# A change to a kernel

A Trainium2 kernel in raw Bass. Each change is traced through the code before it is run; then its result is given, and at the end why.

## The inputs

From the reference program:

~~~python
D_MODEL = 1024
BATCH = 1
SEQ = 256
DEPTH = 2
GRID_W = 64
CTX_LEN = 256
N_MIXERS = 3
N_MOD = 9
D_FF = 2816
MACARON_W = 0.5
NORM_EPS = 1e-6
NEG_INF = -1e9
DA_HEADS = 8
DA_HEAD_DIM = 64
DA_Q_BLOCK = 128
ROPE_BASE = 10000.0
ROPE_PAIRS = DA_HEAD_DIM // 4
NA_HEADS = 16
NA_HEAD_DIM = D_MODEL // NA_HEADS
NA_ROWS = 8
NA_COLS = 16
RW_HEAD = 64
RW_HEADS = D_MODEL // RW_HEAD
RW_DECAY_LORA = 64
RW_AAA_LORA = 64
RW_GATE_LORA = 160
RW_LN_EPS = 64e-5
HEAD_DIM = 64
N_EVEN = (DEPTH + 1) // 2
N_ODD = DEPTH // 2
D_FF_2 = ((8 * D_MODEL // 3 + 255) // 256) * 256
POOL_WINDOWS = (2, 4, 8, 16)
POOL_GROUPS = len(POOL_WINDOWS)
POOL_WIDTH = D_MODEL // 4
POOL_GC = POOL_WIDTH // POOL_GROUPS
ATTN_Q_HEADS = (3 * D_MODEL // 4) // HEAD_DIM
ATTN_KV_HEADS = ATTN_Q_HEADS // 3
GQA_GROUP = ATTN_Q_HEADS // ATTN_KV_HEADS
WINDOW = 128
ATTN_BLOCK = 128
ROPE_THETA = 10000.0
EVEN_IN = POOL_WIDTH + (ATTN_Q_HEADS + 2 * ATTN_KV_HEADS) * HEAD_DIM
CONV_CH = D_MODEL // 2
def setup_inputs(seed=0):
    out = dict(first_inputs(seed))
    for name, value in second_inputs(seed + 1).items():
        if name != "x":
            out[name + "_2"] = value
    return out
def setup_inputs(seed=0):
    import zlib
    import numpy as np
    out = dict(_drawn_inputs(seed))
    spreads = {}
    factors = {'na_rpb': 4.749,
     'ev_sink_2': 8.0,
     'cv_dw_b_2': 7.066,
     'cv_ln_g_2': 4.908,
     'cv_ln_b_2': 28.35,
     'ssm_conv_b_2': 3.985,
     'ssm_D_2': 6.189,
     'ssm_norm_w_2': 5.143}
    for name, (base, spread) in spreads.items():
        noise = np.random.default_rng([zlib.crc32(name.encode()), seed]).standard_normal(out[name].shape)
        drawn = base * np.exp(spread * noise) if base else spread * noise
        out[name] = jnp.asarray(drawn.astype(out[name].dtype))
    for name, factor in factors.items():
        out[name] = (out[name] * factor).astype(out[name].dtype)
    return out
~~~

## The kernel

This version passes the check below. Parts that the changes do not touch are left out, as marked.

~~~python
from contextlib import ExitStack
import numpy as np
import concourse.bass as bass
from concourse import mybir
F32 = mybir.dt.float32
F32R = mybir.dt.float32r
BF16 = mybir.dt.bfloat16
ACT = mybir.ActivationFunctionType
ALU = mybir.AluOpType
AX_X = mybir.AxisListType.X
P = 128
D = 1024
KT = D // P
SEQ = 256
# ... lines 15 to 26 left out
CONV_K = 31
# ... lines 28 to 108 left out
def build_program(nc, t, out):
    plan = weight_plan()
    slot_cols, first, count_of, source = [], {}, {}, []
    for name, src, row, n, cols in plan:
        first[name], count_of[name] = len(slot_cols), n
# ... lines 114 to 120 left out
    for n, (g, layer, m, kt, conds) in enumerate(ada):
# ... lines 122 to 124 left out
    with ExitStack() as ctx:
# ... lines 126 to 134 left out
        def sem(name):
            return ctx.enter_context(nc.semaphore(name))
# ... lines 137 to 148 left out
        v_cols = xn[:].rearrange("p (k q) -> p k q", q=P)
        junk = place("squares_unread", [P, D], BF16)
        par = place("params", [P, n_columns], F32)
        A = place("pre_scale", [P, 6, 2, KT], F32)
        B = place("pre_shift", [P, 6, 2, KT], F32)
# ... lines 154 to 198 left out
        w_used = sem("w_used")
# ... lines 200 to 221 left out
        post_root = sem("post_root")
        post_inverse = sem("post_inverse")
        y_taken = sem("y_taken")
        h_ready = sem("h_ready")
        pre_summed = sem("pre_summed")
        pre_mean = sem("pre_mean")
        pre_root = sem("pre_root")
        pre_inverse = sem("pre_inverse")
        xn_ready = sem("xn_ready")
        xn_turned = sem("xn_turned")
        v_ready = sem("v_ready")
        uhi_ready = sem("uhi_ready")
        u_ready = sem("u_ready")
        out_done = sem("out_done")
        chain = {"dve": 0, "act": 0, "table": 0}
        def link(eng, ins):
            which, s = ("dve", dve_step) if eng is nc.vector else ("act", act_step)
            chain[which] += 1
            ins.then_inc(s, 1)
            eng.wait_ge(s, chain[which])
        def load_table(func):
            n = chain["table"]
# ... lines 244 to 247 left out
        begins = {s: first[f"in{s}x" if s in FFNS else f"in{s}"] for s in range(5, 12)}
# ... lines 249 to 255 left out
        def load_slot(sp, g):
# ... lines 257 to 259 left out
            src, row = source[g]
            sp.dma_start(raw[:, g % RING, 0:n], t[src][row]).then_inc(raw_landed[g % RING], 16)
# ... lines 262 to 268 left out
        def make_high(g):
            act = nc.scalar
            act.wait_ge(raw_landed[g % RING], 16 * (g // RING + 1))
            if g in lead_of:
                name = next(m for m, _, _, n, _ in plan if m.startswith("out") and first[m] + n == g - lead_of[g])
                act.wait_ge(w_used, first[name])
            elif ring_pos[g] >= RING:
                act.wait_ge(w_used, in_ring[ring_pos[g] - RING] + 1)
            n = slot_cols[g]
            act.activation(w_high(g)[:, 0:n], raw[:, g % RING, 0:n], ACT.Copy).then_inc(w_hi_ready, 1)
# ... lines 279 to 351 left out
        def sum_ada(n):
# ... lines 353 to 358 left out
            for i, c in enumerate(conds):
                if before + i:
                    dve.wait_ge(ada_used, before + i)
                dve.tensor_tensor_reduce(ada_terms[:], ada_w[:, ada_slot(n)], cond[:, c], 1.0, 0.0, ALU.mult,
                                         ALU.add, mod_sum[:, layer * N_MOD + m, c, kt:kt + 1]).then_inc(ada_used, 1)
            if kt == KT - 1:
                take_mod(layer, m, conds, n)
        def take_mod(layer, m, conds, n):
# ... lines 367 to 369 left out
            bias = pcol("ada_b", lm * KT, (lm + 1) * KT)
# ... lines 371 to 383 left out
        def await_pre_mod(eng, s, c):
            layer, m = s // 3, 3 * (s % 3)
            eng.wait_ge(pre_mod_ready, 1 + max(n for n, (l, k, cs) in enumerate(pre_mods)
                                               if l == layer and k in (m, m + 1) and c in cs))
# ... lines 388 to 418 left out
        def await_y(eng, s, c, tt):
            if tt == 0:
                eng.wait_ge(y_first_done, PASSES.index((s, c)) + 1)
            else:
                name = f"out{s}{'xc'[c]}"
                eng.wait_ge(w_used, first[name] + count_of[name])
        HALF = [slice(0, 512), slice(512, D)]
        def post_event(s, c, tt):
            return 2 * PASSES.index((s, c)) + tt
        def pre_event(s, c, tt):
            return 2 * PRES.index((s, c)) + tt
        def double(s):
            return s >= 6 and s % 3 != 1
        def post_square(s, c, tt, half, wait_taken=False):
# ... lines 433 to 451 left out
        def post_average(s, c, tt):
# ... lines 453 to 455 left out
            dve.tensor_scalar(post_col[:, 2, p:p + 1], post_col[:, 0, p:p + 1], post_col[:, 1, p:p + 1],
                              (4.0 if double(s) else 1.0) * EPS, ALU.add, ALU.add).then_inc(post_mean, 1)
# ... lines 458 to 498 left out
        def stat_dve(s, c, tt):
# ... lines 500 to 502 left out
            dve.tensor_scalar(pre_col[:, 2, e:e + 1], pre_col[:, 0, e:e + 1], pre_col[:, 1, e:e + 1], EPS, ALU.add,
                              ALU.add).then_inc(pre_mean, 1)
            dve.wait_ge(pre_root, e + 1)
            dve.reciprocal(pre_col[:, 4, e:e + 1], pre_col[:, 3, e:e + 1]).then_inc(pre_inverse, 1)
            if e > 1:
                if PRES[(e - 1) // 2][0] < 6:
                    dve.wait_ge(u_ready, 2 * e)
                else:
                    dve.wait_ge(xn_turned, 2 * e)
# ... lines 512 to 514 left out
            for half in range(2):
                dst, src = normed(e)[:, HALF[half]], h[:, 2 * c + tt, HALF[half]]
                if s < 6:
                    ins = dve.tensor_scalar(dst, src, pre_col[:, 4, e:e + 1], None, ALU.mult)
                else:
                    ins = dve.scalar_tensor_tensor(dst, src, pre_col[:, 4, e:e + 1], pre_gain[:, HALF[half]], ALU.mult,
                                                   ALU.mult)
                ins.then_inc(xn_ready, 1)
        def first_stat_dve(tt):
            dve = nc.vector
            e = pre_event(0, 0, tt)
            dve.wait_ge(pre_summed, 2 * e + 2)
            dve.tensor_scalar(pre_col[:, 2, e:e + 1], pre_col[:, 0, e:e + 1], pre_col[:, 1, e:e + 1], EPS, ALU.add,
                              ALU.add).then_inc(pre_mean, 1)
            dve.wait_ge(pre_root, e + 1)
            dve.reciprocal(pre_col[:, 4, e:e + 1], pre_col[:, 3, e:e + 1]).then_inc(pre_inverse, 1)
        def first_normed_act(tt):
            act = nc.scalar
            e = pre_event(0, 0, tt)
            act.wait_ge(pre_inverse, e + 1)
            for half in range(2):
                act.activation(normed(e)[:, HALF[half]], h[:, tt, HALF[half]], ACT.Identity,
                               scale=pre_col[:, 4, e:e + 1]).then_inc(xn_ready, 1)
        def normed(e):
            return t1 if e == 1 else xn
        def turn_pe(s, c, tt):
            pe = nc.tensor
            e = pre_event(s, c, tt)
            for half in range(2):
# ... lines 544 to 548 left out
                ins.then_inc(xn_turned, 1)
        def turned(s, c, tt, half):
            return u_pair(s, c, tt)[:, half].rearrange("p (k q) -> p k q", q=P)
        def part_act(s, c, tt):
            act = nc.scalar
            e = pre_event(s, c, tt)
            cols = slice(tt * P, (tt + 1) * P)
            for half in range(2):
                kts = slice(4 * half, 4 * half + 4)
# ... lines 558 to 576 stand in the diff
                src = v_cols[:, kts] if s < 6 else turned(s, c, tt, half)
                dve.tensor_tensor(u[:, c, 1, kts, cols], src, u[:, c, 0, kts, cols].bitcast(F32), ALU.subtract)\
                    .then_inc(u_ready, 1)
        def first_cols(tt):
            return normed(tt)[:].rearrange("p (k q) -> p k q", q=P)
        def first_part_act(half):
            act = nc.scalar
            act.wait_ge(xn_turned, half + 1)
            act.wait_ge(first_mod_ready, half + 1)
            for k in range(4):
                kt = 4 * half + k
                ins = act.activation(first_cols(0)[:, kt], turned(0, 0, 0, half)[:, k], ACT.Identity,
                                     scale=A[:, 0, 0, kt:kt + 1], bias=B[:, 0, 0, kt:kt + 1])
            ins.then_inc(v_ready, 1)
            act.wait_ge(v_ready, 2 * half + 2)
            for tt in range(2):
                act.activation(u[:, 0, 0, 4 * half:4 * half + 4, tt * P:(tt + 1) * P],
                               first_cols(tt)[:, 4 * half:4 * half + 4], ACT.Copy).then_inc(uhi_ready, 1)
        def first_shift_dve(half):
            dve = nc.vector
            dve.wait_ge(xn_turned, 2 + half + 1)
            dve.wait_ge(first_mod_ready, half + 1)
            for k in range(4):
                kt = 4 * half + k
                ins = dve.tensor_scalar(first_cols(1)[:, kt], turned(0, 0, 1, half)[:, k], A[:, 0, 0, kt:kt + 1],
                                        B[:, 0, 0, kt:kt + 1], ALU.mult, ALU.add)
            ins.then_inc(v_ready, 1)
# ... lines 604 to 610 left out
        def await_u(eng, s, c, tt):
            eng.wait_ge(u_ready, 2 * pre_event(s, c, tt) + 2)
# ... lines 613 to 646 left out
        def ffn_in_pe(s, c):
            pe = nc.tensor
            g0, b0 = first[f"in{s}{'xc'[c]}"], gates_before(s, c)
            def half_of(f, half, tt):
# ... lines 651 to 665 left out
                ps, hi, lo = bank[gate_in(s, c, f, tt)], w_high(g), w_rest(g)
                kts = [(4 * half + k, slice(k * 512, (k + 1) * 512)) for k in range(4)]
                if f == 0 and exposed(s):
                    pe.wait_ge(uhi_ready, 2 * pre_event(s, c, tt) + half + 1)
# ... lines 670 to 672 left out
                    pe.wait_ge(u_ready, 2 * pre_event(s, c, tt) + half + 1)
# ... lines 674 to 681 left out
                if tt == 1:
                    ins.then_inc(w_used, 1)
                elif half == 1:
                    ins.then_inc(in_first_done, 1)
            def half_by_feature(f, half):
# ... lines 687 to 700 left out
                ps = [bank[b] for b in gate_banks(s, c, f)]
# ... lines 702 to 714 left out
                ins.then_inc(w_used, 1)
# ... lines 716 to 738 left out
        def turn_gate(s, c, f):
# ... lines 740 to 745 left out
            ps = gate_bank(s, c, f)
# ... lines 747 to 757 left out
        def gate_copy(s, c, f, part):
# ... lines 759 to 764 left out
            else:
                act.wait_ge(w_used, slot_in(s, c, f, 1) + 1)
# ... lines 767 to 804 left out
        def silu_act(s, c, f, tt):
# ... lines 806 to 809 left out
            else:
                act.wait_ge(w_used, slot_in(s, c, f, 1) + 1)
# ... lines 812 to 823 left out
        def ghi_act(s, c, f):
# ... lines 825 to 827 left out
            if by_token(s, c, f):
                act.wait_ge(gate_turned, turns_before(s, c, f) + 1)
                act.activation(to.rearrange("p a n -> p (a n)"), gate_bank(s, c, f), ACT.Copy).then_inc(ghi_done, 1)
            else:
                act.wait_ge(gate_done, 2 * n + 2)
                act.activation(to, gt[:, f % 2], ACT.Copy).then_inc(ghi_done, 1)
# ... lines 834 to 879 left out
        def ffn_out_pe(s, c):
# ... lines 881 to 895 left out
            def after(j):
# ... lines 897 to 1048 left out
        proj_taken = sem("proj_taken")
# ... lines 1050 to 1078 left out
        class Projection:
# ... lines 1080 to 1094 left out
            def bank_of(self, c, m):
                if c in self.aside:
                    return self.aside[c][m]
                return bank[2 * (self.group[c] % 2) + m]
# ... lines 1099 to 1104 left out
            def pe_chunk(self, c, tiles=(0, 1)):
# ... lines 1106 to 1109 left out
                for m in tiles:
# ... lines 1111 to 1120 left out
                    elif self.free_at(c, m) is not None and not self.filled[c]:
                        pe.wait_ge(proj_taken, self.free_at(c, m))
                    if self.group[c] == 1 and m == 0 and not self.filled[c]:
                        pe.wait_ge(y_taken, 4 * PASSES.index((self.s - 1, 1 if self.s < 5 else 0)) + 4)
                    if kind == "t":
# ... lines 1126 to 1130 left out
                        if m == 1:
                            ins.then_inc(w_used, 1)
                        continue
                    for k in range(KT):
                        if kind == "f":
                            cols = slice(k * CHUNK + m * P, k * CHUNK + (m + 1) * P)
                            w_hi, w_lo = w_high(g)[:, cols], w_rest(g)[:, cols]
                            if who == "b":
                                ps = self.bank_of(c, m).rearrange("p (a n) -> p a n", a=2)
# ... lines 1140 to 1148 left out
                    if m == 1:
                        ins.then_inc(w_used, 1)
# ... lines 1151 to 1213 left out
        class Attention:
            LEAST, SUM, INVERSE, LEAST_CTX = 0, 1, 2, 2
# ... lines 1216 to 1231 left out
            def turned(self, i, j, kt):
                if self.copies == 2:
                    return bank[5 + j][:, kt * P:(kt + 1) * P]
                return bank[5 + i % 2][:, j * SEQ + kt * P:j * SEQ + (kt + 1) * P]
# ... lines 1236 to 1247 left out
            def pe(self):
                pe = nc.tensor
                n = len(self.items)
                for i in range(2, n + 3):
# ... lines 1252 to 1276 left out
                    if self.after:
                        self.after["pe"](i)
            def exponentials(self, i):
# ... lines 1280 to 1282 left out
                for j in range(2):
                    act.wait_ge(att_least, 2 * (self.n0 + i) + j + 1)
                    act.activation(self.exps(i)[:, j], self.scores(i)[:, j, 0:self.keys], ACT.Exp, scale=-1.0,
                                   bias=self.col(self.LEAST, i, j), accum_out=self.col(self.SUM, i, j))\
                        .then_inc(att_exp, 1)
                if self.sinks:
                    for j in range(2):
                        head = self.items[i]["head"] + j
                        act.activation(sink_e[:, 2 * i + j:2 * i + j + 1], pcol("sink", head, head + 1), ACT.Exp,
                                       bias=self.col(self.LEAST, i, j)).then_inc(att_sum, 1)
            def act(self):
                act = nc.scalar
                n = len(self.items)
                nk = self.keys // P
                for i in range(2, n + 3):
                    if 2 <= i < n + 2:
# ... lines 1299 to 1302 left out
                        if self.copies == 2:
                            for j in range(2):
                                act.activation(attn_pt[:, t_ % 2, j], bank[5 + j].rearrange("p (k q) -> p k q", q=P),
                                               ACT.Copy).then_inc(att_pt, 1)
                        else:
                            act.activation(attn_pt[:, t_ % 2, :, 0:nk],
                                           bank[5 + t_ % 2].rearrange("p (j k q) -> p j k q", j=2, q=P), ACT.Copy)\
                                .then_inc(att_pt, 1)
                    if i < n:
                        self.exponentials(i)
                    if i >= 3:
# ... lines 1314 to 1319 stand in the diff
                dve.wait_ge(att_scored, self.n0 + i + 1)
                scores = self.scores(i)
                if not self.sinks:
                    link(dve, dve.tensor_reduce(self.col(self.LEAST_CTX, i, at=32), scores[:, :, SEQ:self.keys],
                                                AX_X, ALU.min))
                for j in range(2):
                    least = minus_sink[:, it["head"] + j:it["head"] + j + 1] if self.sinks else \
                        self.col(self.LEAST_CTX, i, j, at=32)
                    part = scores[:, j, 0:SEQ]
                    dve.tensor_tensor_reduce(part, part, it["bias"][j], 1.0, least, ALU.add, ALU.min,
                                             self.col(self.LEAST, i, j)).then_inc(att_least, 1)
            def dve(self):
                dve = nc.vector
                n = len(self.items)
                for i in range(1, n + 4):
                    if 2 <= i < n:
                        self.least(i)
                    if 1 <= i <= n:
                        t_ = i - 1
                        dve.wait_ge(att_exp, 2 * (self.n0 + t_ + 1))
                        if self.sinks:
                            dve.wait_ge(att_sum, self.s0 + 2 * t_ + 2)
                            link(dve, dve.tensor_tensor(self.col(self.SUM, t_), self.col(self.SUM, t_),
                                                        sink_e[:, 2 * t_:2 * t_ + 2], ALU.add))
# ... lines 1344 to 1348 left out
                    if i >= 4:
                        t_, it = i - 4, self.items[i - 4]
# ... lines 1351 to 1353 left out
                    if self.after:
                        self.after["dve"](i)
# ... lines 1356 to 1364 left out
        def shift_act(r0, t_, ps, scale):
            act = nc.scalar
            if t_ >= 4:
                act.wait_ge(rope_done, r0 + t_ - 3)
            for q in range(4):
                to, of = slice(32 * q, 32 * q + 32), slice(32 * (q ^ 1), 32 * (q ^ 1) + 32)
                ins = act.activation(shifted[to, t_ % 4], ps[of, 0:SEQ], ACT.Copy, scale=scale)
            return ins
        def rope_dve(r0, t_, m, src, cos, sin, taken):
            dve = nc.vector
            dve.wait_ge(proj_taken, taken)
            if t_:
                dve.wait_ge(rope_done, r0 + t_)
            link(dve, dve.tensor_tensor(ta[:, 0, 0:SEQ], src[:, m, 0:SEQ], cos, ALU.mult))
            link(dve, dve.tensor_tensor(ta[:, 1, 0:SEQ], shifted[:, t_ % 4], sin, ALU.mult))
            dve.tensor_tensor(src[:, m, 0:SEQ], ta[:, 0, 0:SEQ], ta[:, 1, 0:SEQ], ALU.add).then_inc(rope_done, 1)
        class DiffAttention:
            def __init__(self, s=1):
# ... lines 1383 to 1397 left out
                items = []
# ... lines 1399 to 1413 left out
            def pe(self, pe):
                for c in range(14):
                    mixer_chunk_pe(self.proj, 1, c)
                pe.wait_ge(proj_taken, self.proj.base + 24)
                self.score(0)
                self.proj.pe_chunk(14)
                pe.wait_ge(proj_taken, self.proj.base + 28)
# ... lines 1421 to 1423 left out
            def out(self, pe):
# ... lines 1425 to 1430 left out
                def after(j):
                    if j == 0:
                        turn_pe(2, 0, 0)
                out_pe(1, 0, tokens(self.ohi, 0), tokens(self.olo, 0),
                       ready=lambda k, tt: pe.wait_ge(self.sem["rest"], k + 1), after=turn_last)
                out_pe(1, 1, tokens(self.ohi, 1), tokens(self.olo, 1), after=after,
                       between=lambda: turn_pe(2, 0, 1))
            def act(self, act):
                g0 = self.proj.g0
                for c in range(16):
# ... lines 1441 to 1449 left out
                    act.wait_ge(w_used, g0 + c + 1)
                    for m in range(2):
                        e, ps = 2 * c + m, self.proj.bank_of(c, m)
                        if 4 <= c < 12:
                            scale = 0.125 if e < 16 else 1.0
                            act.activation(self.qk[:, e - 8], ps, ACT.Copy, scale=scale)
                            ins = shift_act(self.r0, e - 8, ps, scale)
                            ins.then_inc(proj_taken, 1)
                        elif c % 2:
                            v = self.v[:, m if c < 4 else 2 + m, c % 4 // 2 * 512:(c % 4 // 2 + 1) * 512]
                            act.activation(v, ps, ACT.Copy).then_inc(proj_taken, 2)
# ... lines 1461 to 1468 left out
            def dve(self, dve):
# ... lines 1470 to 1491 left out
                dve.wait_ge(w_used, g0 + 16)
# ... lines 1493 to 1499 left out
            MINUS_MAX, SUM, REST = 0, 1, 2
# ... lines 1501 to 1519 left out
            def score(self, i):
                pe, S = nc.tensor, self.sem
                it = self.items[i]
                if i % 4 == 0:
                    pe.wait_ge(rope_done, self.r0 + KT + i // 4 + 1)
# ... lines 1525 to 1529 left out
            def exponentials(self, i):
# ... lines 1531 to 1535 left out
                for j in range(2):
                    m = 2 * i + j
                    act.activation(self.e[:, m % 4, 0:keys], self.scores(i)[:, j, 0:keys], ACT.Exp,
                                   bias=attn_cols[:, self.MINUS_MAX, m:m + 1],
# ... lines 1540 to 1555 left out
            def attend_pe(self):
                pe, S = nc.tensor, self.sem
                n = len(self.items)
                for i in range(2, n + 3):
                    if i < n:
                        self.score(i)
                    if i == 3:
                        pe.wait_ge(proj_taken, self.proj.base + self.proj.n)
# ... lines 1564 to 1566 left out
                    if 2 <= i < n + 2:
# ... lines 1568 to 1574 left out
                        ins.then_inc(S["turned"], 1)
# ... lines 1576 to 1579 left out
            def attend_act(self):
                act, S = nc.scalar, self.sem
                n = len(self.items)
                for i in range(2, n + 3):
                    if 2 <= i < n + 2:
                        t_ = i - 2
                        nk = self.items[t_]["keys"] // P
                        act.wait_ge(S["turned"], t_ + 1)
                        if t_ >= 2:
                            act.wait_ge(S["pv"], t_ - 1)
                        act.activation(attn_pt1[:, t_ % 2, 0:nk],
                                       bank[6][:, 0:nk * P].rearrange("p (k q) -> p k q", q=P),
                                       ACT.Copy).then_inc(S["copied"], 1)
# ... lines 1593 to 1608 left out
            def attend_dve(self):
                dve, S = nc.vector, self.sem
                n = len(self.items)
                for i in range(1, n + 2):
                    if 2 <= i < n:
                        self.largest(i)
                    if 1 <= i <= n:
# ... lines 1616 to 1622 left out
                        if t_ >= 2:
                            dve.wait_ge(S["turned"], t_ - 1)
                        e = self.e[:, self.maps_of(t_), 0:keys]
                        dve.scalar_tensor_tensor(attn_p[:, t_ % 2, 0:keys], e[:, 1], self.ratio(t_), e[:, 0], ALU.mult,
                                                 ALU.add).then_inc(S["probs"], 1)
# ... lines 1628 to 1635 left out
            def mean(self, n):
# ... lines 1637 to 1640 left out
                dve.scalar_tensor_tensor(self.of_batch(n, "mean"), self.of_batch(n, "mean"), EPS,
                                         self.of_batch(n, "square"), ALU.mult, ALU.add).then_inc(S["mean"], 1)
# ... lines 1643 to 1650 left out
            def scale(self, hh):
# ... lines 1652 to 1676 left out
        class Neighbourhood:
            def __init__(self, s=4):
# ... lines 1679 to 1691 left out
                items = []
# ... lines 1693 to 1703 left out
            def banks_taken_pe(self, i):
                if i in (2, 3):
                    nc.tensor.wait_ge(proj_taken, self.proj.base + 26 + 2 * i)
            def loads(self, sp):
                sp.dma_start(self.bias[:].rearrange("p a b -> p (a b)"), t["na_bias"]).then_inc(const_landed, 16)
# ... lines 1709 to 1714 left out
            def pe(self, pe):
                for c in range(14):
                    mixer_chunk_pe(self.proj, 4, c)
                pe.wait_ge(proj_taken, self.proj.base + 26)
                self.att.score(0)
                self.proj.pe_chunk(14)
                pe.wait_ge(proj_taken, self.proj.base + 28)
# ... lines 1722 to 1724 left out
            def out(self, pe):
                out_pe(4, 0, lambda k, tt: self.ohi[:, k, tt * P:(tt + 1) * P],
                       lambda k, tt: self.olo[:, k, tt * P:(tt + 1) * P],
                       ready=lambda k, tt: pe.wait_ge(att_rest, self.att.n0 + 2 * k + 2))
            def act(self, act):
                g0 = self.proj.g0
                for c in range(16):
# ... lines 1732 to 1740 left out
                    act.wait_ge(w_used, g0 + c + 1)
                    for m in range(2):
                        e, ps = 2 * c + m, self.proj.bank_of(c, m)
                        if c < 4 or 8 <= c < 12:
                            if c % 2:
                                v = self.v[:, m if c < 4 else 2 + m, c % 4 // 2 * 512:(c % 4 // 2 + 1) * 512]
                                act.activation(v, ps, ACT.Copy).then_inc(proj_taken, 2)
                        elif c >= 12:
                            act.activation(self.q[:, e - 24], ps[:, 0:SEQ], ACT.Copy, scale=-0.125)\
                                .then_inc(proj_taken, 1)
                        else:
                            act.activation(self.k[:, e - 8], ps, ACT.Copy).then_inc(proj_taken, 1)
# ... lines 1753 to 1755 left out
            def dve(self, dve):
                for c in range(16):
# ... lines 1758 to 1766 left out
                    if c >= 14:
                        self.att.least(c - 14)
                self.att.dve()
        class Even:
            def __init__(self, s=7):
# ... lines 1772 to 1783 left out
                self.r0 = total["rope"]
# ... lines 1785 to 1788 left out
                items = []
                for n in range(0, EV_QH, 2):
                    kvs = [EV_HEADS[n + j] // 3 for j in range(2)]
                    assert [kv % 2 for kv in kvs] == [0, 1]
                    for qt in range(2):
                        cols = slice(qt * P, (qt + 1) * P)
                        items.append({
                            "q": [self.q[heads_in(j), 2 + n // 2, cols] for j in range(2)],
                            "k": [self.q[heads_in(j), kvs[j] // 2, :] for j in range(2)],
                            "bias": [self.const_tile[:, qt * SEQ:(qt + 1) * SEQ]] * 2, "head": n,
# ... lines 1799 to 1815 stand in the diff
                sp.dma_start(self.rope[:], t["rope2"]).then_inc(const_landed, 16)
                sp.dma_start(self.pw[:], t["pool_w"]).then_inc(const_landed, 16)
            def pool(self, pool):
                pass
            def pe(self, pe):
                self.proj.pe_chunk(0, (0,))
                self.proj.pe_chunk(1, (0,))
                turn_pe(7, 0, 1)
                self.proj.pe_chunk(0, (1,))
                self.proj.pe_chunk(1, (1,))
                for c in range(1, 5):
                    if c > 1:
                        self.proj.pe_chunk(c)
                    if c == 2:
                        pe.wait_ge(const_landed, 16 * self.const)
                        pe.wait_ge(proj_taken, self.proj.base + 4)
# ... lines 1832 to 1846 left out
                pe.wait_ge(proj_taken, self.proj.base + 6)
                self.att.score(0)
                self.proj.pe_chunk(5, (0,))
                pe.wait_ge(proj_taken, self.proj.base + 8)
                self.att.score(1)
                self.proj.pe_chunk(5, (1,))
                pe.wait_ge(self.done, 4)
                self.att.pe()
            def out(self, pe):
                out_pe(7, 0, lambda k, tt: self.ohi[:, k, tt * P:(tt + 1) * P],
                       lambda k, tt: self.olo[:, k, tt * P:(tt + 1) * P],
                       ready=lambda k, tt: pe.wait_ge(att_rest, self.att.n0 + 2 * max(k - 1, 1)))
            def act(self, act):
                g0 = self.proj.g0
                load_table(ACT.Exp)
                for c in range(6):
                    highs(g0 + c + LEAD)
                    if c == 5:
                        self.att.exponentials(0)
                        self.att.exponentials(1)
                    act.wait_ge(w_used, g0 + c + 1)
                    for m in range(2):
# ... lines 1869 to 1879 stand in the diff
                            act.activation(self.pooled[:, n], bank[6 + n][:, 0:SEQ], ACT.Copy).then_inc(self.taken, 1)
                    if c == 3:
                        act.wait_ge(self.mixed, 3)
                        for n in range(2):
                            act.activation(self.ohi[:, n], bank[4 + n][:, 0:SEQ], ACT.Copy,
                                           scale=pcol("pool_scale", n, n + 1)).then_inc(self.taken, 1)
                self.att.act()
            def dve(self, dve):
                g0 = self.proj.g0
                for c in range(6):
# ... lines 1890 to 1893 left out
                    if c == 5:
                        self.att.least(0)
                        rests(g0 + 4 + LEAD)
                        self.att.least(1)
                    if c >= 3:
                        for t_ in (2 * c - 6, 2 * c - 5):
                            rope_dve(self.r0, t_, t_, self.q, self.rope[:, 0:SEQ], self.rope[:, SEQ:],
# ... lines 1901 to 1907 left out
                self.att.dve()
# ... lines 1909 to 1911 left out
        def attention_setup_dve(dve):
            lam_init = 0.8 - 0.6
            lv = pcol("lam").rearrange("p (a d) -> p a d", d=HD)
            link(dve, dve.tensor_tensor_reduce(ta[:, 0, 0:HD], lv[:, 0], lv[:, 1], 1.0, 0.0, ALU.mult, ALU.add,
                                               small[:, 1:2]))
            dve.tensor_tensor_reduce(ta[:, 1, 0:HD], lv[:, 2], lv[:, 3], 1.0, 0.0, ALU.mult, ALU.add,
# ... lines 1918 to 1920 left out
            link(dve, dve.tensor_scalar(minus_lam, small[:, 3:4], -lam_init, None, ALU.add))
# ... lines 1922 to 1927 left out
        class Odd:
# ... lines 1929 to 1978 left out
            def release(self, e):
                if e < 4:
                    return self.sem["glu_tokens"], e + 1
                return (self.sem["glu"], e // 2 + 1) if e < 8 else (proj_taken, self.base + e - 8 + 1)
            def first_pe(self, pe, c, tt, kts):
# ... lines 1984 to 1993 left out
                if kts[-1] == KT - 1:
                    ins.then_inc(w_used if tt else self.sem["half_chunk"], 1)
# ... lines 1996 to 2006 left out
            def dve_tap(self, dve, j):
# ... lines 2008 to 2010 left out
                w, src = pcol("dw_w", n * CONV_K + k, n * CONV_K + k + 1), self.gp[:, n, k:k + SEQ]
# ... lines 2012 to 2017 left out
            def pool_tap(self, pool, n, k):
                S = self.sem
                w, src = pcol("dw_w", n * CONV_K + k, n * CONV_K + k + 1), self.gp[:, n, k:k + SEQ]
                count = (n - 2) * CONV_K + k
                if k == 0:
                    pool.tensor_scalar(self.g[:, n], src, w, pcol("dw_b", n, n + 1), ALU.mult, ALU.add)                        .then_inc(S["glu_pool"], 1)
# ... lines 2024 to 2028 left out
                else:
                    if count >= 2:
                        pool.wait_ge(S["glu_pool"], count - 1)
                    pool.tensor_scalar(tb[:, k % 2, 0:SEQ], src, w, None, ALU.mult).then_inc(S["pool_tap"], 1)
# ... lines 2033 to 2035 left out
                pool.tensor_tensor(self.g[:, n], self.g[:, n], term, ALU.add).then_inc(S["glu_pool"], 1)
            def product(self, act, p):
# ... lines 2038 to 2042 left out
                w, src = pcol("dw_w", n * CONV_K + k, n * CONV_K + k + 1), self.gp[:, n, k:k + SEQ]
                act.activation(self.prod[:, p % 8], src, ACT.Identity, scale=w).then_inc(S["product"], 1)
            def pool(self, pool):
                S = self.sem
                pool.wait_ge(w_used, self.proj.g0)
# ... lines 2048 to 2067 left out
            def conv(self, dve, p):
                S = self.sem
                dve.wait_ge(S["conv_first"], 2 * p + 2)
                for k in range(1, 4):
                    for idx in (2 * p, 2 * p + 1):
                        step = 6 * p + 2 * (k - 1) + idx % 2
                        w, src = pcol("cw", idx * 4 + k, idx * 4 + k + 1), self.xp[:, idx, k:k + SEQ]
                        if k > 1:
                            dve.wait_ge(S["conv"], step - 1)
                        dve.scalar_tensor_tensor(self.x[:, idx] if k == 3 else self.conv_sum(idx), src, w,
                                                 self.conv_sum(idx), ALU.mult, ALU.add).then_inc(S["conv"], 1)
            def act(self, act):
# ... lines 2080 to 2084 left out
                for c in range(17):
                    highs(g0 + c + LEAD)
                    if c == 15:
                        act.wait_ge(S["cum_ready"], 1)
                        act.activation(self.cum[:], bank[7][:], ACT.Copy).then_inc(S["cum_high"], 1)
                    if 6 <= c < 14:
                        for idx in (2 * c - 12, 2 * c - 11):
                            act.wait_ge(proj_taken, self.base + 2 + idx + 1)
                            if idx >= 6:
                                act.wait_ge(S["conv"], 6 * (idx // 2 - 2))
                            act.activation(self.conv_sum(idx), self.xp[:, idx, 0:SEQ], ACT.Identity,
                                           scale=pcol("cw", idx * 4, idx * 4 + 1),
                                           bias=pcol("cb", idx, idx + 1)).then_inc(S["conv_first"], 1)
# ... lines 2098 to 2100 left out
                    if c < 2:
                        for tt in range(2):
                            if tt:
                                act.wait_ge(w_used, g0 + c + 1)
# ... lines 2105 to 2109 left out
                    act.wait_ge(w_used, g0 + c + 1)
# ... lines 2111 to 2115 left out
                    elif c == 4:
                        for m in range(2):
                            act.activation(self.dt[:, 0, 32 * m:32 * m + 32], bank[m][:, 0:2 * SSM_H], ACT.Copy)\
                                .then_inc(proj_taken, 1)
                    else:
                        for m in range(2):
# ... lines 2122 to 2128 left out
                            ins.then_inc(proj_taken, 1)
                    if c == 6:
                        act.wait_ge(S["dt_exp"], 1)
                        act.activation(self.dt[:, 1], self.dt[:, 1], ACT.Exp, scale=-1.0).then_inc(S["dt_exp"], 1)
# ... lines 2133 to 2137 left out
                    if c == 9:
                        act.wait_ge(const_landed, 16 * self.const)
                        act.activation(self.eye[:], ident[:], ACT.Copy).then_inc(S["tables"], 1)
                        act.activation(self.cut[:, 0:2].rearrange("p b n -> p (b n)"), self.tri[:, 0], ACT.Copy)\
                            .then_inc(S["tables"], 1)
                        act.activation(self.cut[:, 2], self.tri[:, 0, 0:P], ACT.Copy).then_inc(S["tables"], 1)
                        act.activation(self.cut[:, 3], self.tri[:, 1, P:SEQ], ACT.Copy).then_inc(S["tables"], 1)
# ... lines 2145 to 2154 left out
                for hh in range(SSM_H):
# ... lines 2156 to 2159 left out
                    for way, st, (a, b), _ in self.PARTS:
                        ins = act.activation(self.seg[:, hh % 2, a:b], self.exponents(hh)[:, a:b], ACT.Exp,
                                             bias=self.cols[:, way, st, hh:hh + 1])
# ... lines 2163 to 2175 left out
                    if hh == 14:
                        for n in range(4):
                            act.wait_ge(S["ln_scaled"], n + 1)
                            act.activation(self.g[:, n], self.g[:, n], ACT.Silu, scale=pcol("ln_g", n, n + 1),
                                           bias=pcol("ln_b", n, n + 1))\
# ... lines 2181 to 2191 left out
            def dve(self, dve):
                S, g0 = self.sem, self.proj.g0
                for c in range(17):
# ... lines 2195 to 2214 left out
                    if c == 5:
                        dve.wait_ge(proj_taken, self.base + 2)
# ... lines 2217 to 2222 left out
                    if c == 6:
                        dve.wait_ge(S["dt_exp"], 2)
                        dve.tensor_scalar(dt[:, 2], dt[:, 1], 1.0, None, ALU.add).then_inc(S["dt_u"], 1)
# ... lines 2226 to 2277 left out
            def scale_x(self, dve, half):
                S = self.sem
                for st in range(2):
                    dve.wait_ge(S["turned"], 2 * half + st + 1)
# ... lines 2282 to 2314 left out
            def centre(self, dve):
                S = self.sem
                dve.wait_ge(S["ln_sum"], 1)
                for n in range(4):
                    dve.scalar_tensor_tensor(self.g[:, n], bank[2][:, 0:SEQ], -1.0 / 512, self.g[:, n], ALU.mult,
                                             ALU.add).then_inc(S["ln_centred"], 1)
            def pe(self, pe):
# ... lines 2322 to 2342 left out
                pe.wait_ge(proj_taken, self.base + self.proj.n - 8)
                self.c_dot_b(pe, 0)
                self.c_dot_b(pe, 1)
                for n in range(4):
# ... lines 2347 to 2352 left out
                    ins.then_inc(S["turned"], 1)
# ... lines 2354 to 2440 left out
        for n, (g, *_) in enumerate(ada):
            if first_after_da <= n < first_after_da + ADA_RING:
                spot = first["in2x"] + 2
            else:
                spot = first["in0x"] + 8 if n < ADA_RING else ada[n - ADA_RING][0] + AHEAD
            ada_after.setdefault(spot, []).append(n)
        store_after = {ada[ada_done[l, m, cs] - 1][0] + AHEAD + 1: 3 * l + m // 3 for l, m, cs in post_mods}
        store_spot = {s: g for g, s in store_after.items()}
        gain_spots = {(0, 0): 0, (0, 1): first["in0c"] + 1, (1, 0): first["v1x"] + 1, (1, 1): first["out1c"] + 1,
                      (2, 0): first["in2x"] + 1, (2, 1): first["in2c"] + 1, (3, 0): first["in3x"] + 1,
                      (3, 1): first["in3c"] + 1, (4, 0): first["v4x"] + 1, (7, 0): first["in7"] + 1,
                      (10, 0): first["in10"] + 1}
        for s in (5, 6, 8, 9, 11):
            gain_spots[s, 0] = first[f"in{s}x"] + 3
        gain_after = {}
        for (s, c), g in gain_spots.items():
            gain_after.setdefault(max(g + AHEAD, store_spot.get(s, 0)), []).append((s, c))
        pre_gain_after = {gain_spots[s - 1, 0] + AHEAD: s for s in range(6, 12)}
        mixer_after = {first["in0c"] + 4: 1, first["v4x"] + AHEAD: 4, first["in7"] + AHEAD - 1: 7, first["in10"] + AHEAD: 10}
        def between_slots(sp, g):
            if g == first["in2x"] + 2:
# ... lines 2462 to 2464 left out
            for n in ada_after.get(g, []):
                load_ada(sp, n)
            if g in store_after:
                store_post_mod(sp, store_after[g])
            for s, c in gain_after.get(g, []):
                load_post_gain(sp, s, c)
            if g in pre_gain_after:
                load_pre_gain(sp, pre_gain_after[g])
# ... lines 2473 to 2479 stand in the diff
        def _(sp):
            load_cond(sp, 0)
            load_first(sp, 0)
            load_first(sp, 1)
            sp.dma_start(h[:, 0:2], t["tokens"][0:2].rearrange("a p d -> p a d")).then_inc(in_landed[0], 16)
            sp.dma_start(par[:], t["params"]).then_inc(par_landed, 16)
            sp.dma_start(ident[:], t["identity"]).then_inc(par_landed, 16)
            load_first(sp, 2)
# ... lines 2488 to 2654 left out
    t_ = np.arange(SEQ)
# ... lines 2656 to 2690 left out
def kernel(**inputs):
# ... lines 2692 to 2700 left out
    turned = hd.reshape(2, 2, 16).transpose(1, 0, 2).ravel()
# ... lines 2702 to 2761 left out
~~~

## The check

Each version is built for the chip and then run in the instruction-level simulator with its race detector on. The run must end, and the outputs must be finite and agree with the reference within bounds. A version can fail by a data race, a semaphore race, a deadlock, NaN or inf, wrong values, a read of memory that it has not written, or a refusal by the build. The simulator fills memory that was never written with NaN and refuses most reads of bytes that still belong to an earlier tile.

## Change 1, to the kernel above

~~~diff
--- before.py
+++ after.py
@@ -558,19 +558,33 @@
                 act.wait_ge(xn_turned, 2 * e + half + 1)
                 src = turned(s, c, tt, half)
                 if s < 6:
-                    await_pre_mod(act, s, c)
-                    for k in range(4):
-                        kt = 4 * half + k
-                        ins = act.activation(v_cols[:, kt], src[:, k], ACT.Identity, scale=A[:, s, c, kt:kt + 1],
-                                             bias=B[:, s, c, kt:kt + 1])
-                    ins.then_inc(v_ready, 1)
+                    if s < 5 or half == 0:
+                        await_pre_mod(act, s, c)
+                        for k in range(4):
+                            kt = 4 * half + k
+                            ins = act.activation(v_cols[:, kt], src[:, k], ACT.Identity, scale=A[:, s, c, kt:kt + 1],
+                                                 bias=B[:, s, c, kt:kt + 1])
+                        ins.then_inc(v_ready, 1)
                     act.wait_ge(v_ready, 2 * e + half + 1)
                     src = v_cols[:, kts]
                 act.activation(u[:, c, 0, kts, cols], src, ACT.Copy).then_inc(uhi_ready, 1)
+        def shift_dve(s, c, tt):
+            dve = nc.vector
+            e = pre_event(s, c, tt)
+            dve.wait_ge(xn_turned, 2 * e + 2)
+            await_pre_mod(dve, s, c)
+            for k in range(4):
+                kt = 4 + k
+                ins = dve.tensor_scalar(v_cols[:, kt], turned(s, c, tt, 1)[:, k], A[:, s, c, kt:kt + 1],
+                                        B[:, s, c, kt:kt + 1], ALU.mult, ALU.add)
+            dve.wait_ge(v_ready, 2 * e + 1)
+            ins.then_inc(v_ready, 1)
         def part_dve(s, c, tt):
             dve = nc.vector
             e = pre_event(s, c, tt)
             cols = slice(tt * P, (tt + 1) * P)
+            if s == 5:
+                shift_dve(s, c, tt)
             for half in range(2):
                 kts = slice(4 * half, 4 * half + 4)
                 dve.wait_ge(uhi_ready, 2 * e + half + 1)
@@ -1314,6 +1328,8 @@
                         t_, it = i - 3, self.items[i - 3]
                         act.wait_ge(att_pv, self.n0 + t_ + 1)
                         act.activation(it["out"][0], self.out_bank(t_), ACT.Copy).then_inc(att_high, 1)
+                    if self.after and "act" in self.after:
+                        self.after["act"](i)
             def least(self, i):
                 dve = nc.vector
                 it = self.items[i]
@@ -1799,17 +1815,26 @@
                             "v": [lambda kt, kv=kv: self.v[:, kt, kv * HD:(kv + 1) * HD] for kv in kvs],
                             "ready": (rope_done, self.r0 + 3 + n // 2),
                             "out": (self.ohi[:, 2 + n // 2, cols], self.olo[:, 2 + n // 2, cols])})
-                self.att = Attention(items, SEQ, sinks=True, after={"pe": self.last_turns_pe, "dve": self.last_turns_dve},
-                                     turn=1)
+                self.att = Attention(items, SEQ, sinks=True, after={"pe": self.last_turns_pe, "act": self.last_copies_act,
+                                                                "dve": self.last_turns_dve}, turn=1)
             def last_turns_pe(self, i):
                 if i in (2, 3):
                     nc.tensor.wait_ge(proj_taken, self.proj.base + 6 + 2 * i)
+            def last_copies_act(self, i):
+                if i in (2, 3):
+                    self.copy(5, i - 2)
+            def copy(self, c, m):
+                e, ps = 2 * c + m, self.proj.bank_of(c, m)
+                scale = 1.0 if e < 6 else -0.125
+                nc.scalar.activation(self.q[:, e - 4], ps[:, 0:SEQ], ACT.Copy, scale=scale)
+                ins = shift_act(self.r0, e - 4, ps, scale)
+                ins.then_inc(proj_taken, 1)
             def last_turns_dve(self, i):
-                if 1 <= i < 3:
-                    t_ = 5 + i
+                if 3 <= i < 5:
+                    t_ = 3 + i
                     rope_dve(self.r0, t_, t_, self.q, self.rope[:, 0:SEQ], self.rope[:, SEQ:],
                              self.proj.base + 4 + t_ + 1)
-                if i == 3:
+                if i == 5:
                     rests(self.proj.g0 + 5 + LEAD)
             def loads(self, sp):
                 sp.dma_start(self.const_tile[:], t["ev_const"]).then_inc(const_landed, 16)
@@ -1869,11 +1894,8 @@
                         e, ps = 2 * c + m, self.proj.bank_of(c, m)
                         if c == 1:
                             act.activation(self.uv[:, m], ps, ACT.Copy).then_inc(proj_taken, 2)
-                        elif c >= 2:
-                            scale = 1.0 if e < 6 else -0.125
-                            act.activation(self.q[:, e - 4], ps[:, 0:SEQ], ACT.Copy, scale=scale)
-                            ins = shift_act(self.r0, e - 4, ps, scale)
-                            ins.then_inc(proj_taken, 1)
+                        elif 2 <= c < 5:
+                            self.copy(c, m)
                     if c == 2:
                         for n in range(2):
                             act.wait_ge(self.mixed, n + 1)
@@ -2473,7 +2495,7 @@
             if g in mixer_after:
                 s = mixer_after[g]
                 if s > 1:
-                    sp.wait_ge(w_used, first["v4x" if s == 4 else f"in{s}"] + 2 * (s > 4))
+                    sp.wait_ge(w_used, first["v4x" if s == 4 else f"in{s}"] + 2 * (s > 7))
                 mixers[s].loads(sp)
         block = ctx.enter_context(nc.Block())
         @block.sync
~~~

### Trace

1. Hunks in order.
 - `part_act`: for s = 5, half 1 no longer shifts on ScalarE. It touches `v_cols` (a view of `xn`), the `turned` PSUM banks, `A`, `B`, `v_ready` and `uhi_ready`.
 - New `shift_dve`: VectorE shifts k-tiles 4 to 7 for s = 5 and increments `v_ready`. `part_dve` calls it first.
 - `Attention.act`: calls an optional `after["act"]`.
 - `Even`: `last_copies_act` and `copy` move chunk 5's projection copies into attention trips 2 and 3. The rope calls move to VectorE trips 3 and 4, and `rests` moves to trip 5.
 - `Even.act`: the loop calls `self.copy` only for chunks 2 to 4.
 - `between_slots`: the wait for mixer 7's loads drops from `first["in7"] + 2` to `first["in7"]`.

2. Operands of `shift_dve`. `dve.tensor_scalar(v_cols[:, kt], turned(s, c, tt, 1)[:, k], A[...], B[...], ALU.mult, ALU.add)` has one PSUM tensor input, two fp32 `[P, 1]` scalars and an SBUF output. That is legal: the Trainium skill's VectorE page allows pointer scalars of one shared dtype, and its PSUM page lets VectorE read PSUM. `A` and `B` are covered by `await_pre_mod(dve, s, c)`. For s = 5 that gives layer 1, m = 6, the same call ScalarE uses. The k-tiles are 4 to 7, exactly those ScalarE gave up.

3. Does the write into `xn` half 1 hit a PE read? `dve.wait_ge(xn_turned, 2 * e + 2)` waits for both transposes of event e, so PE has finished reading `xn`. ScalarE writes half 0 after `2 * e + 1`. The halves are disjoint columns. In PSUM, `turned(..., half)` takes `[:, half]`, which unfolds to four tiles of 128 fp32 columns, 2 KiB, one bank's worth. ScalarE on half 0 and VectorE on half 1 then use different banks, provided `u_pair`'s two halves start on bank boundaries; its definition is left out.

4. `v_ready` counts for one event. Let e be the s = 5 event and let the count on entry be 2e. The intended path has two steps:
 - ScalarE's half 0 increments to 2e + 1.
 - VectorE's half 1 increments to 2e + 2.

 ScalarE waits for `2 * e + half + 1` before each `u` high copy: 2e + 1 for half 0, 2e + 2 for half 1. The totals agree, so later events start at the right value and no wait starves.

5. Can the increments arrive in the other order? The lines in `shift_dve` are, in issue order, four `tensor_scalar` instructions, the last kept as `ins`, then `dve.wait_ge(v_ready, 2 * e + 1)`, then `ins.then_inc(v_ready, 1)`. The last line issues nothing. It attaches an increment to the fourth `tensor_scalar`, which is already in the queue ahead of the wait. The wait therefore holds only what follows it, namely `part_dve`'s `dve.wait_ge(uhi_ready, ...)` and the subtraction. It does not hold the increment, which fires when `ins` completes. The Trainium skill's PSUM page says exactly this of engine-attached updates: they fire on instruction completion.

6. Does anything else order ScalarE's half 0 before `ins`? `ins` is behind `xn_turned >= 2e + 2`, from PE, and `pre_mod_ready`. ScalarE's half 0 is behind `xn_turned >= 2e + 1` and the same modulation semaphore. Neither event of `xn_turned` depends on ScalarE's half 0 shift; PE turns both halves without looking at `v_ready` in the printed lines. Lines 544 to 548 are left out, but a PE wait on event e's own half 0 shift would have to sit between its two transposes, and no printed line suggests one. Earlier `u_ready` and `uhi_ready` waits on VectorE concern event e - 1. The two increments are unordered.

7. Consequence in numbers. If VectorE finishes first, `v_ready` goes 2e to 2e + 1 through the half 1 increment. ScalarE's half 0 `act.wait_ge(v_ready, 2 * e + 1)` passes while its own four activations into `v_cols[:, 0:4]` may still be in flight. The next activation reads `v_cols[:, kts]` into `u[:, c, 0, ...]`. That is an unguarded same-engine read after write. Even on a schedule where ScalarE happens to be first, the wait at 2e + 1 can be met by either engine's increment, which is a semaphore race by structure. It applies to every s = 5 event.

8. Is the first-event code the same shape? `first_part_act` waits for `2 * half + 2`, so its half 0 threshold counts increments from both engines. Its fuller ordering depends on the call sites, which are left out. It does not close step 6, since the s = 5 path waits for one increment of two possible ones.

9. `Even` counts. Chunk 1 ends at `base + 4`, chunk 4 at `base + 10`, and `copy(5, 0)` and `copy(5, 1)` give 11 and 12. PE waits for 10 after trip 2 and 12 after trip 3. VectorE's trip 3 gives t_ = 6 and waits for `base + 4 + 7` = 11; trip 4 gives t_ = 7 and waits for 12.

10. Is there a cycle? ScalarE's trip 2 needs turn 0 and `least(2)`, both issued before VectorE's trip 3 wait on 11. ScalarE's trip 3 needs turn 1, from PE's trip 3 body ahead of its wait on 12, and `least(3)`, which VectorE issues at the top of trip 3. Every wait points backwards. `shift_act` for t_ = 6 and 7 waits for `rope_done` r0 + 3 and r0 + 4, done in `Even.dve` before attention. Items 8 and 10 need ropes r0 + 7 and r0 + 8, produced at trips 3 and 4. No deadlock appears.

11. `act.wait_ge(w_used, g0 + c + 1)` still runs for c = 5 before `self.att.act()`, so the moved copies read finished banks. The reuse of those banks by attention keeps its PE thresholds. What mixer 7's tiles overlay is in left-out lines, so whether dropping two slots from the load wait is safe cannot be settled here.

12. Weighing. The misplaced wait in `shift_dve` is met at s = 5, before any s = 7 code runs, and it exists on every schedule. A possible overlay race in the mixer 7 loads is later and unproven. The in-flight `v_cols` read is a consequence of the same fault, so the forecast is a semaphore race on `v_ready`, with a data race as the next most likely label.

Verdict before the run: it fails with a semaphore race (chance of passing: 8 in 100).

### Result

The version failed with a semaphore race.

~~~text
SemaphoreRace: Activation (I-4308) waits for semaphore $155 v_ready >= 41, which can be met by Activation (I-4306) (incremented it to 41) and also by DVE (I-9403) (incremented it to 42): on hardware the wait may pass after either.
~~~

## Why change 1 failed

Another version passed the same check. Against the failing version:

~~~diff
--- before.py
+++ after.py
@@ -230,6 +230,7 @@
         xn_ready = sem("xn_ready")
         xn_turned = sem("xn_turned")
         v_ready = sem("v_ready")
+        v_shifted = sem("v_shifted")
         uhi_ready = sem("uhi_ready")
         u_ready = sem("u_ready")
         out_done = sem("out_done")
@@ -565,7 +566,12 @@
                             ins = act.activation(v_cols[:, kt], src[:, k], ACT.Identity, scale=A[:, s, c, kt:kt + 1],
                                                  bias=B[:, s, c, kt:kt + 1])
                         ins.then_inc(v_ready, 1)
-                    act.wait_ge(v_ready, 2 * e + half + 1)
+                    if s < 5:
+                        act.wait_ge(v_ready, 2 * e + half + 1)
+                    elif half:
+                        act.wait_ge(v_shifted, tt + 1)
+                    else:
+                        act.wait_ge(v_ready, 2 * pre_event(5, 0, 0) + tt + 1)
                     src = v_cols[:, kts]
                 act.activation(u[:, c, 0, kts, cols], src, ACT.Copy).then_inc(uhi_ready, 1)
         def shift_dve(s, c, tt):
@@ -577,8 +583,7 @@
                 kt = 4 + k
                 ins = dve.tensor_scalar(v_cols[:, kt], turned(s, c, tt, 1)[:, k], A[:, s, c, kt:kt + 1],
                                         B[:, s, c, kt:kt + 1], ALU.mult, ALU.add)
-            dve.wait_ge(v_ready, 2 * e + 1)
-            ins.then_inc(v_ready, 1)
+            ins.then_inc(v_shifted, 1)
         def part_dve(s, c, tt):
             dve = nc.vector
             e = pre_event(s, c, tt)
~~~

`shift_dve` issues its last `tensor_scalar`, then `dve.wait_ge(v_ready, 2 * e + 1)`, and only afterwards attaches `ins.then_inc(v_ready, 1)` to the instruction already queued. The wait therefore holds back later VectorE work, not that increment.

ScalarE's half 0 shift also increments `v_ready`, and nothing printed orders the two. With e = 20 both start from 40. In the reported run I-4306 made it 41 and I-9403 made it 42. In the other order VectorE makes it 41, so I-4308, waiting for 41, may pass while ScalarE's own shift is unfinished. That I-4308 is the half 0 `ACT.Copy` wait is likely from 2 * 20 + 1; the message prints no source line.

The deciding rule, an engine-attached increment fires on completion of its instruction, is the PSUM page's; that two possible increments make a fault is the message's.

The repair cures it. VectorE now increments only `v_shifted`, awaited at `tt + 1`. For s = 5 `v_ready` comes from ScalarE alone, awaited at `2 * pre_event(5, 0, 0) + tt + 1`, which is 41 for tt = 0. Dropping the misplaced wait loses nothing.

A chip could be harmed: the copy could read old `v_cols` values. The VectorE page says same-engine program order does not make a read-after-write safe. Not run.

The trace in hindsight. The forecast was right. Steps 5 and 6 decided it, by seeing that `ins` is queued ahead of the wait and that nothing printed orders the two engines' increments. Step 7's threshold 2e + 1 is the message's 41 at e = 20, and step 4's total 2e + 2 is its 42. Step 3 rests on the left-out `u_pair`, step 6 on the left-out lines in `turn_pe`, and step 10's "Every wait points backwards" partly on attention lines not printed. Step 11's doubt about the earlier mixer 7 loads stays in the passing version, whose diff does not touch it; the simulator did not object there, which says nothing about a chip. Step 9's counts of 10, 11 and 12 recount correctly.

To carry over. When half of one engine's work moves to another engine that increments the same semaphore, check whether a wait for an intermediate count can be met by either. Check too that any ordering wait is issued before the incrementing instruction itself, not merely before its `then_inc` line.
